# # Start-up phase: transposed and normalised input built in half-sequence pieces, with a new PSUM bank layout and a new order of work on the scalar and vector engines

A Trainium2 kernel in raw Bass, reviewed for correctness before it was run.

## The reference

~~~python
import jax, jax.numpy as jnp
from jax import lax
import numpy as np
D_MODEL = 1024
BATCH = 1
SEQ = 512
DEPTH = 1
CHUNK = 64
Q_BLOCK = 64
ROPE_THETA = 500000.0
EPS = 1e-6
A_HEADS = 8
A_HEAD_DIM = 64
A_WIDTH = A_HEADS * A_HEAD_DIM
IDX_HEADS = 16
IDX_DIM = 64
TOPK_MAX = 256
B_HEADS = 4
B_HEAD_DIM = 128
B_WIDTH = B_HEADS * B_HEAD_DIM
CONV_WIDTH = 4
IN_SIZES = (
    A_WIDTH, A_WIDTH, A_WIDTH, A_WIDTH,
    IDX_HEADS * IDX_DIM, IDX_DIM, IDX_HEADS,
    B_WIDTH, B_WIDTH, B_WIDTH, B_WIDTH, B_WIDTH,
    B_HEADS, B_HEADS,
    D_MODEL, D_MODEL,
)
N_IN = sum(IN_SIZES)
kernel_name = 'hybrid_dsa_mlstm_gated_merge'
def rmsnorm(x, g):
    x32 = x.astype(jnp.float32)
    y = x32 * lax.rsqrt(jnp.mean(x32 * x32, axis=-1, keepdims=True) + EPS)
    return (y * g.astype(jnp.float32)).astype(x.dtype)
def head_norm(x, g):
    shp = x.shape
    x32 = x.astype(jnp.float32).reshape(shp[:-1] + (B_HEADS, B_HEAD_DIM))
    mu = jnp.mean(x32, axis=-1, keepdims=True)
    var = jnp.mean(jnp.square(x32 - mu), axis=-1, keepdims=True)
    y = ((x32 - mu) * lax.rsqrt(var + EPS)).reshape(shp)
    return (y * g.astype(jnp.float32)).astype(x.dtype)
def partial_rope(x, pos):
    d = x.shape[-1]
    rd = d // 4
    half = rd // 2
    inv = ROPE_THETA ** (-(jnp.arange(half, dtype=jnp.float32) * 2.0 / rd))
    ang = pos.astype(jnp.float32)[:, None] * inv[None, :]
    cos = jnp.cos(ang)[:, None, :]
    sin = jnp.sin(ang)[:, None, :]
    x32 = x.astype(jnp.float32)
    x1, x2, rest = x32[..., :half], x32[..., half:rd], x32[..., rd:]
    out = jnp.concatenate([x1 * cos - x2 * sin, x1 * sin + x2 * cos, rest], axis=-1)
    return out.astype(x.dtype)
def causal_conv(u, w, b):
    K = w.shape[0]
    S = u.shape[1]
    up = jnp.pad(u, ((0, 0), (K - 1, 0), (0, 0)))
    return sum(up[:, j:j + S] * w[j] for j in range(K)) + b
def dsa_attention(q, k, v, qi, ki, wi, k_sel):
    Bsz, S, H, Dh = q.shape
    nblk = S // Q_BLOCK
    kchunk = jnp.arange(S) // CHUNK
    ki32 = ki.astype(jnp.float32)
    def blocks(a):
        return jnp.moveaxis(a.reshape((Bsz, nblk, Q_BLOCK) + a.shape[2:]), 1, 0)
    qpos = jnp.arange(S).reshape(nblk, Q_BLOCK)
    def one_block(args):
        q_b, qi_b, wi_b, pos_b = args
        s_idx = jnp.einsum('bthd,bsd->bths', qi_b.astype(jnp.float32), ki32) * (IDX_DIM ** -0.5)
        score = jnp.einsum('bth,bths->bts', wi_b.astype(jnp.float32), jax.nn.relu(s_idx))
        qchunk = pos_b // CHUNK
        admissible = kchunk[None, :] <= qchunk[:, None]
        score = jnp.where(admissible[None], score, -jnp.inf)
        _, idx = lax.top_k(score, k_sel)
        valid = (idx // CHUNK) <= qchunk[None, :, None]
        k_g = jax.vmap(lambda kb, ib: kb[ib])(k, idx)
        v_g = jax.vmap(lambda vb, ib: vb[ib])(v, idx)
        logits = jnp.einsum('bthd,btjhd->bthj', q_b.astype(jnp.float32),
                            k_g.astype(jnp.float32)) * (Dh ** -0.5)
        logits = jnp.where(valid[:, :, None, :], logits, -jnp.inf)
        p = jax.nn.softmax(logits, axis=-1)
        out = jnp.einsum('bthj,btjhd->bthd', p, v_g.astype(jnp.float32))
        return out.astype(q.dtype)
    out = lax.map(one_block, (blocks(q), blocks(qi), blocks(wi), qpos))
    return jnp.moveaxis(out, 0, 1).reshape(Bsz, S, H * Dh)
def mlstm_chunkwise(q, k, v, log_i, log_f):
    Bsz, H, S, dk = q.shape
    dv = v.shape[-1]
    nc = S // CHUNK
    def to_chunks(a):
        a = a.astype(jnp.float32)
        return jnp.moveaxis(a.reshape((Bsz, H, nc, CHUNK) + a.shape[3:]), 2, 0)
    xs = (to_chunks(q), to_chunks(k), to_chunks(v), to_chunks(log_i), to_chunks(log_f))
    causal = jnp.tril(jnp.ones((CHUNK, CHUNK), dtype=bool))
    def step(carry, xc):
        C, n, m = carry
        qc, kc, vc, li, lf = xc
        b = jnp.cumsum(lf, axis=-1)
        D = jnp.where(causal, b[..., :, None] - b[..., None, :] + li[..., None, :], -jnp.inf)
        m_inter = b + m[..., None]
        m_t = jnp.maximum(m_inter, jnp.max(D, axis=-1))
        w_inter = jnp.exp(m_inter - m_t)
        P = jnp.exp(D - m_t[..., None])
        s_qk = jnp.einsum('bhtd,bhsd->bhts', qc, kc) * P
        num = (w_inter[..., None] * jnp.einsum('bhtd,bhde->bhte', qc, C)
               + jnp.einsum('bhts,bhse->bhte', s_qk, vc))
        den = w_inter * jnp.einsum('bhtd,bhd->bht', qc, n) + jnp.sum(s_qk, axis=-1)
        h = num / jnp.maximum(jnp.abs(den), jnp.exp(-m_t))[..., None]
        b_L = b[..., -1]
        g = b_L[..., None] - b + li
        m_new = jnp.maximum(b_L + m, jnp.max(g, axis=-1))
        decay = jnp.exp(b_L + m - m_new)
        wk = jnp.exp(g - m_new[..., None])
        C_new = decay[..., None, None] * C + jnp.einsum('bhs,bhsd,bhse->bhde', wk, kc, vc)
        n_new = decay[..., None] * n + jnp.einsum('bhs,bhsd->bhd', wk, kc)
        return (C_new, n_new, m_new), h
    init = (jnp.zeros((Bsz, H, dk, dv), jnp.float32),
            jnp.zeros((Bsz, H, dk), jnp.float32),
            jnp.zeros((Bsz, H), jnp.float32))
    _, hs = lax.scan(step, init, xs)
    return jnp.moveaxis(hs, 0, 2).reshape(Bsz, H, S, dv)
def setup_inputs(seed: int = 0) -> dict:
    key = jax.random.key(seed)
    ks = jax.random.split(key, 12)
    f32 = jnp.float32
    x = jax.random.normal(ks[0], (BATCH, SEQ, D_MODEL), f32)
    norm_g = 1.0 + 0.05 * jax.random.normal(ks[1], (DEPTH, D_MODEL), f32)
    w_in = jax.random.normal(ks[2], (DEPTH, D_MODEL, N_IN), f32) * D_MODEL ** -0.5
    conv_w = jax.random.normal(ks[3], (DEPTH, CONV_WIDTH, 2 * B_WIDTH), f32) * CONV_WIDTH ** -0.5
    conv_b = 0.02 * jax.random.normal(ks[4], (DEPTH, 2 * B_WIDTH), f32)
    b_igate = 0.1 * jax.random.normal(ks[5], (DEPTH, B_HEADS), f32)
    b_fgate = 3.0 + 3.0 * jax.random.uniform(ks[6], (DEPTH, B_HEADS), f32)
    head_norm_g = 1.0 + 0.05 * jax.random.normal(ks[7], (DEPTH, B_WIDTH), f32)
    w_branch_a = jax.random.normal(ks[8], (DEPTH, A_WIDTH, D_MODEL), f32) * A_WIDTH ** -0.5
    w_branch_b = jax.random.normal(ks[9], (DEPTH, B_WIDTH, D_MODEL), f32) * B_WIDTH ** -0.5
    w_out = jax.random.normal(ks[10], (DEPTH, D_MODEL, D_MODEL), f32) * D_MODEL ** -0.5
    final_norm_g = 1.0 + 0.05 * jax.random.normal(ks[11], (D_MODEL,), f32)
    return {'x': x, 'norm_g': norm_g, 'w_in': w_in, 'conv_w': conv_w, 'conv_b': conv_b,
            'b_igate': b_igate, 'b_fgate': b_fgate, 'head_norm_g': head_norm_g,
            'w_branch_a': w_branch_a, 'w_branch_b': w_branch_b, 'w_out': w_out,
            'final_norm_g': final_norm_g}
def reference(x, norm_g, w_in, conv_w, conv_b, b_igate, b_fgate, head_norm_g,
              w_branch_a, w_branch_b, w_out, final_norm_g):
    Bsz, S, _ = x.shape
    pos = jnp.arange(S)
    k_sel = min(TOPK_MAX, S // 4)
    offsets = np.cumsum(IN_SIZES)[:-1]
    for l in range(DEPTH):
        h = rmsnorm(x, norm_g[l])
        (a_q, a_k, a_v, a_z, i_q, i_k, i_w,
         b_q, b_k, b_v, b_z, b_o, b_i, b_f, g_a, g_b) = jnp.split(h @ w_in[l], offsets, axis=-1)
        q_a = partial_rope(a_q.reshape(Bsz, S, A_HEADS, A_HEAD_DIM), pos)
        k_a = partial_rope(a_k.reshape(Bsz, S, A_HEADS, A_HEAD_DIM), pos)
        v_a = a_v.reshape(Bsz, S, A_HEADS, A_HEAD_DIM)
        q_i = partial_rope(i_q.reshape(Bsz, S, IDX_HEADS, IDX_DIM), pos)
        k_i = partial_rope(i_k[:, :, None, :], pos)[:, :, 0]
        w_i = i_w * IDX_HEADS ** -0.5
        o_a = dsa_attention(q_a, k_a, v_a, q_i, k_i, w_i, k_sel)
        y_a = (o_a * jax.nn.silu(a_z)) @ w_branch_a[l]
        qk_b = jax.nn.silu(causal_conv(jnp.concatenate([b_q, b_k], axis=-1), conv_w[l], conv_b[l]))
        q_b, k_b = jnp.split(qk_b, 2, axis=-1)
        def heads(t):
            return t.reshape(Bsz, S, B_HEADS, B_HEAD_DIM).transpose(0, 2, 1, 3)
        log_i = (b_i + b_igate[l]).astype(jnp.float32).transpose(0, 2, 1)
        log_f = jax.nn.log_sigmoid((b_f + b_fgate[l]).astype(jnp.float32)).transpose(0, 2, 1)
        cell = mlstm_chunkwise(heads(q_b), heads(k_b) * B_HEAD_DIM ** -0.5, heads(b_v), log_i, log_f)
        cell = cell.transpose(0, 2, 1, 3).reshape(Bsz, S, B_WIDTH).astype(x.dtype)
        h_b = head_norm(jax.nn.sigmoid(b_o) * cell, head_norm_g[l])
        y_b = (h_b * jax.nn.silu(b_z)) @ w_branch_b[l]
        merged = jax.nn.sigmoid(g_a) * y_a + jax.nn.sigmoid(g_b) * y_b
        x = x + merged @ w_out[l]
    return rmsnorm(x, final_norm_g)
_drawn_inputs = setup_inputs
def setup_inputs(seed=0):
    import zlib
    import numpy as np
    out = dict(_drawn_inputs(seed))
    spreads = {}
    factors = {'conv_b': 8.0, 'b_igate': 8.0, 'head_norm_g': 3.752}
    for name, (base, spread) in spreads.items():
        noise = np.random.default_rng([zlib.crc32(name.encode()), seed]).standard_normal(out[name].shape)
        drawn = base * np.exp(spread * noise) if base else spread * noise
        out[name] = __import__('jax').numpy.asarray(drawn.astype(out[name].dtype))
    for name, factor in factors.items():
        out[name] = (out[name] * factor).astype(out[name].dtype)
    return out
~~~

## The kernel before

This version passed the check below.

Parts that the change does not touch are left out, as marked.

~~~python
from contextlib import ExitStack
import concourse.bass as bass
from concourse import mybir
ALU = mybir.AluOpType
ACT = mybir.ActivationFunctionType
F32 = mybir.dt.float32
F32R = mybir.dt.float32r
P = 128
D_MODEL = 1024
SEQ = 512
CHUNK = 64
EPS = 1e-6
A_HEADS, A_DIM = 8, 64
IDX_HEADS, IDX_DIM = 16, 64
B_HEADS, B_DIM = 4, 128
CONV_WIDTH = 4
TOPK = min(256, SEQ // 4)
ROPE_THETA = 500000.0
ROT = A_DIM // 4
HALF = ROT // 2
WIDTH = 512
TILES = SEQ // P
KT = D_MODEL // P
KW = WIDTH // P
SIZES = (("aq", 512), ("ak", 512), ("av", 512), ("az", 512), ("iq", 1024), ("ik", 64), ("iw", 16),
         ("bq", 512), ("bk", 512), ("bv", 512), ("bz", 512), ("bo", 512), ("bi", 4), ("bf", 4),
         ("ga", 1024), ("gb", 1024))
COL = {}
N_IN = 0
# ... lines 30 to 32 left out
SMALL_A = IDX_DIM + IDX_HEADS
SMALL = SMALL_A + 2 * B_HEADS
GROUPS = ("iq0", "iq1", "aq", "ak", "bq", "bk", "bv", "av", "bo", "bz", "az")
GROUP_COL = {"iq0": COL["iq"], "iq1": COL["iq"] + WIDTH, **{n: COL[n] for n in GROUPS[2:]}}
CHAN_GROUPS = ("bq", "bk")
UNITS = [("small", 0)] + [(g, j) for g in GROUPS for j in ((3, 2, 1) if g in ("iq0", "iq1") else range(TILES))]
UNIT = {u: n for n, u in enumerate(UNITS)}
N_IQ = 6
STAGED = [u for u in UNITS if u[0] in ("iq0", "iq1", "aq", "ak")]
SLOT = 1024
N_SMALL_SLOTS = 1
GATE0 = N_SMALL_SLOTS + 4 * len(GROUPS)
OUT0 = GATE0 + 3 * KT
N_SLOTS = OUT0 + KT
DVE_SLOTS = (0, OUT0 + 2, OUT0 + 4, OUT0 + 6, OUT0 + 7)
RAW = 3
LAST_PLACE = OUT0 + KT - 2
LATE0 = OUT0 + KT - 3
SPLIT = 7
RELUS = 4
def group_slot(g):
    return N_SMALL_SLOTS + 4 * GROUPS.index(g)
SCORES = [(i, h) for i in (3, 2, 1) for h in range(IDX_HEADS)]
ATTN = [(i, h) for i in range(TILES) for h in range(A_HEADS)]
def first_quarter(g):
    return 4 * [u[0] for u in UNITS].index(g)
def score_place(s):
    return first_quarter("iq1") + 4 + (4 * s) // 5
def attn_place(s):
    return first_quarter("bo") + 7 + s
SPLIT_AT = {attn_place(A_HEADS * i - 6) if i else attn_place(-3): i for i in range(TILES)}
def plan():
# ... lines 65 to 72 left out
    put(first["iq1"] + 3, "gate_cols")
    for n, u in enumerate(STAGED):
        put(4 * UNIT[u] + 4 + 2, "stage_chan", n)
    for s in range(len(SCORES)):
# ... lines 77 to 79 left out
        put(p, "decay_rows", h)
        put(p, "qk_b", h, 0)
        put(p + 1, "qk_b", h, 1)
        put(p + 2, "qk_b", h, 2)
        put(p + 3, "qk_b", h, 3)
        for i in range(TILES):
            put(p + 4 + i, "pv_b", h, i)
    for p in range(len(ATTN) + 4):
        q = attn_place(p)
        if p >= 4:
            put(q, "pv_a", p - 4)
        if 2 <= p < len(ATTN) + 2:
            put(q, "probs_chan", p - 2)
        if p < len(ATTN):
            put(q, "qk_a", p)
    for j in range(TILES):
        put(first["bz"] + 4 * j + 7, "out_b_chan", j)
        if j < TILES - 1:
            put(first["az"] + 4 * j + 6, "out_a_chan", j)
    return at, first
SIDE, FIRST = plan()
OUT_UNITS = [(i, s, slice(s * WIDTH, (s + 1) * WIDTH)) for i in range(TILES) for s in range(2)][:-1] + \
    [(TILES - 1, 1, slice(WIDTH, WIDTH + WIDTH // 2)), (TILES - 1, 2, slice(WIDTH + WIDTH // 2, 2 * WIDTH))]
LAST_SIDE = ("out_a_chan", TILES - 1)
RING_OF = {"small_tok": "tr", "ik_chan": "tr", "gate_rows": "tr", "gate_cols": "tr", "stage_chan": "tr",
           "decay_rows": "tr", "probs_chan": "tr", "out_a_chan": "tr", "out_b_chan": "tr",
           "score": "q", "qk_b": "q", "qk_a": "q", "pv_b": "o", "pv_a": "o"}
def fills():
    n = {"tr": 0, "q": 0, "o": 0}
    last = {}
    bank, before, order = {}, {}, {}
    for job in [job for p in sorted(SIDE) for job in SIDE[p]] + [LAST_SIDE]:
        order[job] = len(order)
        ring = RING_OF[job[0]]
        if job[0] == "pv_a" and ATTN[job[1]][1]:
            bank[job] = bank[("pv_a", job[1] - 1)]
            before[job] = None
        else:
            bank[job] = n[ring] % 2
            before[job] = last.get((ring, bank[job]))
            n[ring] += 1
        last[(ring, bank[job])] = job
    return bank, before, order
BANK, BEFORE, ORDER = fills()
OUT_ORDER = sorted([("out_a_chan", j) for j in range(TILES)] + [("out_b_chan", j) for j in range(TILES)],
                   key=ORDER.get)
ROUNDS = TOPK // 8
# ... lines 127 to 139 left out
TOPK_AT = round_plan()
NO_KEY = -3.0e38
TAKEN = -3.3e38
BETWEEN = -3.15e38
MASKED = -1.0e30
def hybrid_kernel(nc, x, norm_g, w_in, conv_w, conv_b, b_igate, b_fgate, head_norm_g,
                  w_branch_a, w_branch_b, w_out, final_norm_g, ident_d, rope_d, out):
    ctx = ExitStack()
    with ctx:
        def sem(name):
            return ctx.enter_context(nc.semaphore(name))
# ... lines 151 to 218 left out
        PACKED = P * TILES * (TILES + 1) // 2
# ... lines 220 to 244 left out
        U_LEN = SEQ + CONV_WIDTH
# ... lines 246 to 251 left out
        w_late = [at(f"w_late{n}", [P, SLOT], F32, place)
                  for n, place in enumerate((z_a + 16384, z_a + 20480, z_h + 8192))]
        x_norm = at("x_norm", [P, TILES, D_MODEL], F32, z_f)
        iq_parts = at("iq_parts", [P, 2, IDX_HEADS // 2, 3 * P], F32R, z_f)
        assert z_g1 == z_f + 16384
        qk_b = at("qk_b", [P, 2 * B_HEADS, SEQ], F32, z_f)
        ob_hi = at("ob_hi", [P, KW, SEQ], F32R, z_f)
        ob_lo = at("ob_lo", [P, KW, SEQ], F32R, z_f + 8192)
        v_b = at("v_b", [P, TILES, B_HEADS, B_DIM + 1], F32, z_g1)
        o_a = at("o_a", [P, TILES, WIDTH], F32, z_g1)
        cell = at("cell", [P, TILES, B_HEADS, B_DIM + 1], F32, z_g2)
        sig = at("sig", [P, 2, 2, WIDTH], F32, z_g1)
        prod = at("prod", [P, 2, 2, WIDTH], F32, z_g2)
        x_again = at("x_again", [P, TILES, D_MODEL], F32, z_hhi)
        final_row = at("final_row", [P, D_MODEL], F32, z_a + 8192)
        w_last = [at("w_last_hi", [P, SLOT], F32R, z_a), at("w_last_lo", [P, SLOT], F32R, z_a + 4096)]
        y_tok = at("y_tok", [P, 2, D_MODEL], F32, z_hlo)
        y_norm = at("y_norm", [P, 2, D_MODEL], F32, z_hlo + 8192)
        square = at("square", [P, 2, WIDTH], F32, z_g1)
        pj = [ctx.enter_context(nc.psum_tensor(f"pj{b}", [P, WIDTH], F32)) for b in range(2)]
        tr = [ctx.enter_context(nc.psum_tensor(f"tr{b}", [P, WIDTH], F32)) for b in range(2)]
        qb = [ctx.enter_context(nc.psum_tensor(f"qb{b}", [P, WIDTH], F32)) for b in range(2)]
        ob = [ctx.enter_context(nc.psum_tensor(f"ob{b}", [P, WIDTH], F32)) for b in range(2)]
        start_banks = [pj[0], pj[1], tr[0], tr[1], qb[0], qb[1], ob[0], ob[1]]
        BANKS = {"tr": tr, "q": qb, "o": ob}
        x_in = [sem(f"x_in{j}") for j in range(TILES)]
        const_in = sem("const_in")
        late_in = sem("late_in")
        norm_row_in = sem("norm_row_in")
        final_row_in = sem("final_row_in")
        x_again_in = sem("x_again_in")
        raw_in = [sem(f"raw_in{r}") for r in range(RAW + N_SLOTS - LATE0)]
        hi_made = sem("hi_made")
        lo_by_pool = sem("lo_by_pool")
        lo_by_dve = sem("lo_by_dve")
        slot_used = sem("slot_used")
        x_squared = sem("x_squared")
        x_root = sem("x_root")
        x_scaled = sem("x_scaled")
        x_turned = sem("x_turned")
        h_hi_made = sem("h_hi_made")
        h_lo_made = sem("h_lo_made")
        unit_full = sem("unit_full")
        unit_out = sem("unit_out")
        side_done = sem("side_done")
        small_copied = sem("small_copied")
        ik_ready = sem("ik_ready")
# ... lines 299 to 381 left out
        def wait_lo(eng, n):
            if n in DVE_SLOTS:
                eng.wait_ge(lo_by_dve, DVE_SLOTS.index(n) + 1)
            else:
                eng.wait_ge(lo_by_pool, sum(1 for m in range(n + 1) if m not in DVE_SLOTS))
        def remainder(eng, n):
            eng.wait_ge(hi_made, n + 1)
            m = slot_size(n)
            hi, lo = split_slot(n)
            eng.tensor_tensor(lo[:, 0:m], raw_slot(n)[:, 0:m], hi[:, 0:m].bitcast(F32), ALU.subtract).then_inc(lo_by_dve if n in DVE_SLOTS else lo_by_pool, 1)
        def slot_size(n):
            return KT * SMALL if n == 0 else SLOT
# ... lines 394 to 397 left out
        def wait_read(eng, job):
# ... lines 399 to 426 left out
            else:
                eng.wait_ge(o_lo, OUT_ORDER.index(job) + 1)
        def wait_unit_read(eng, u):
            if u >= len(UNITS) + 2 * KT:
# ... lines 431 to 439 left out
        def wait_slot_used(eng, n):
            if n < N_SMALL_SLOTS:
                eng.wait_ge(unit_full, 1)
            elif n < GATE0:
# ... lines 444 to 446 left out
                else:
                    eng.wait_ge(unit_full, max(u for u, v in enumerate(UNITS) if v[0] == GROUPS[g]) + 1)
            elif n < OUT0:
                c, q = divmod(n - GATE0, 3)
# ... lines 451 to 546 left out
        def _(pool):
# ... lines 548 to 565 left out
            for u, (g, j) in enumerate(UNITS):
# ... lines 567 to 577 left out
                if g == "bz":
                    if j == 0:
                        pool.wait_ge(norm_row_in, 16)
                    pool.wait_ge(zt_made, j + 1)
                    pool.tensor_tensor(gated[:, j % 2, :], gated[:, j % 2, :], norm_b_row[:, :], ALU.mult)\
                        .then_inc(zg_scaled, 1)
            for c in range(KT):
                for n in range(GATE0 + 3 * (c + 1), GATE0 + 3 * (c + 2)):
                    if n not in DVE_SLOTS:
                        remainder(pool, n)
                if c == KT - 1:
                    for n in range(OUT0 + 3, N_SLOTS):
                        if n not in DVE_SLOTS:
                            remainder(pool, n)
                pool.wait_ge(m_hi_made, c + 1)
                pool.tensor_tensor(m_lo[:, c, :], prod[:, c % 2, 0, :], m_hi[:, c, :].bitcast(F32), ALU.subtract)\
                    .then_inc(m_lo_made, 1)
        @block.scalar
        def _(act):
            steps = [0]
            def link(ins):
                steps[0] += 1
                ins.then_inc(act_step, 1)
                act.wait_ge(act_step, steps[0])
            act.dma_start(ident[:, :], ident_d).then_inc(const_in, 16)
            act.dma_start(norm_col[:, :], norm_g).then_inc(const_in, 16)
            act.wait_ge(eps_made, 1)
            link(act.activation(rstd[:, 0:1], eps_col[:, 0:1], ACT.Sqrt))
            for j in range(TILES):
                act.wait_ge(x_in[j], 16)
                act.activation(x_norm[:, j, :], x_tok[:, j, :], ACT.Square, accum_out=sumsq[:, j:j + 1])\
                    .then_inc(x_squared, 1)
                act.wait_ge(x_squared, j + 1)
                act.activation(rstd[:, j:j + 1], sumsq[:, j:j + 1], ACT.Sqrt, bias=eps_col[:, 0:1],
                               scale=1.0 / D_MODEL).then_inc(x_root, 1)
            def round_slot(n):
                act.wait_ge(raw_in[raw_place(n)], raw_count(n))
                if n == LAST_PLACE:
                    act.wait_ge(branch_full, 2 * KT - 1)
                elif slot_before(n) is not None:
                    wait_slot_used(act, slot_before(n))
                m = slot_size(n)
                act.activation(split_slot(n)[0][:, 0:m], raw_slot(n)[:, 0:m], ACT.Copy).then_inc(hi_made, 1)
            round_slot(0)
            act.wait_ge(const_in, 32)
            for k in range(KT):
                act.wait_ge(x_turned, k + 1)
                act.activation(h_hi[:, k, :], start_banks[k][:, :], ACT.Copy, scale=norm_col[:, k:k + 1])\
                    .then_inc(h_hi_made, 1)
                if k in (1, 4, 7):
                    round_slot(1 + k // 3)
            round_slot(4)
            def job_side(job):
                kind = job[0]
                if kind == "ik_chan":
                    wait_full(act, job)
                    act.activation(ik_hi[:, :], bank_of(job)[:, :], ACT.Copy).then_inc(ik_hi_made, 1)
                elif kind == "small_tok":
                    act.wait_ge(gate_in, 1)
                    link(act.activation(gate_t[:, :, :], gate_t[:, :, :], ACT.Exp, scale=-1.0))
                    act.activation(gate_t[:, :, :], gate_t[:, :, :], ACT.Ln, bias=one_col[:, 0:1])\
                        .then_inc(gate_ln, 1)
                elif kind == "gate_cols":
                    act.wait_ge(gate_tok_made, 1)
                    act.activation(en_m[:, :, :], gate_tok[:, 1, :, :], ACT.Exp).then_inc(en_made, 1)
                elif kind == "stage_chan" and STAGED[job[1]][0] == "aq":
                    j = STAGED[job[1]][1]
                    wait_full(act, job)
                    act.activation(q_a[:, :, j * P:(j + 1) * P],
                                   bank_of(job)[:, :].rearrange("p (b t) -> p b t", t=P), ACT.Copy)\
                        .then_inc(q_a_turned, 1)
                elif kind == "stage_chan":
# ... lines 650 to 652 left out
                    for e in range(2):
                        src, hi, _ = part(job, e)
                        act.activation(hi, src, ACT.Copy).then_inc(part_hi_made, 1)
                elif kind == "score":
                    s = job[1]
# ... lines 658 to 662 left out
                    act.activation(relu[:, s % RELUS, 0:w], bank_of(job)[:, 0:w], ACT.Relu,
                                   scale=float(IDX_DIM) ** -0.5).then_inc(relu_made, 1)
                elif kind == "qk_b":
                    h, j = job[1:]
# ... lines 667 to 693 left out
            def evacuate(u):
# ... lines 695 to 698 left out
                if g == "small":
                    act.activation(small_chan[:, :], src[0:SMALL, :], ACT.Copy).then_inc(done, 1)
                elif g in ("iq0", "iq1", "aq", "ak"):
                    n = STAGED.index((g, j))
                    if n >= 2:
                        old = ("stage_chan", n - 2)
                        wait_full(act, old)
                    act.activation(stage[:, n % 2, :], src[:, :], ACT.Copy).then_inc(done, 1)
                elif g in CHAN_GROUPS:
                    b = j + (0 if g == "bq" else B_HEADS)
# ... lines 709 to 722 left out
                elif g == "av":
                    act.activation(v_a[:, j, :], src[:, :], ACT.Copy).then_inc(done, 1)
                else:
                    n = 4 * ("bo", "bz", "az").index(g) + j
                    if 2 <= n < 2 + TILES:
                        act.wait_ge(bo_scaled, n - 1)
                    elif n >= 2 + TILES:
                        act.wait_ge(zt_made, n - 1 - TILES)
                    act.activation(gate_ring[n % 2][:, :], src[:, :], ACT.Tanh, scale=0.5).then_inc(gate_t_made, 1)
            def split_queries(i):
                if i == 0:
# ... lines 734 to 769 left out
            for c in range(KT):
                for n in range(GATE0 + 3 * (c + 1), GATE0 + 3 * (c + 2)):
                    round_slot(n)
                for s in range(2):
                    if c == KT - 1:
                        round_slot(OUT0 + 3 + s)
                    u = len(UNITS) + 2 * c + s
                    act.wait_ge(unit_full, u + 1)
# ... lines 778 to 784 left out
                if c == KT - 1:
                    for n in range(OUT0 + 5, N_SLOTS):
                        round_slot(n)
                act.wait_ge(merged, c + 1)
                act.activation(m_hi[:, c, :], prod[:, c % 2, 0, :], ACT.Copy).then_inc(m_hi_made, 1)
            for m, (i, piece, cols) in enumerate(OUT_UNITS):
                width = cols.stop - cols.start
                act.wait_ge(y_added, m + 1)
                if m >= 2:
                    act.wait_ge(y_squared, m - 1)
                act.activation(square[:, m % 2, 0:width], y_tok[:, i % 2, cols], ACT.Square,
                               accum_out=out_sq[:, i, piece:piece + 1]).then_inc(y_squared, 1)
                if cols.stop == D_MODEL:
                    act.wait_ge(y_squared, m + 1)
                    act.wait_ge(y_ms, i + 1)
                    act.activation(out_rstd[:, i:i + 1], out_sq[:, i, piece:piece + 1], ACT.Sqrt,
                                   bias=out_ms[:, i:i + 1], scale=1.0 / D_MODEL).then_inc(y_root, 1)
                    act.wait_ge(y_rstd, i + 1)
                    act.wait_ge(y_gained, m + 1)
                    half = y_norm[:, i % 2, WIDTH:D_MODEL]
                    act.activation(half, half, ACT.Copy, scale=out_rstd[:, i:i + 1]).then_inc(y_scaled_act, 1)
                    act.wait_ge(y_scaled_act, i + 1)
                    act.dma_start(out.rearrange("(t p) d -> p t d", p=P)[:, i, WIDTH:D_MODEL], half)\
                        .then_inc(stored[i % 2], 16)
        @block.vector
        def _(dve):
            steps = [0]
            def link(ins):
                steps[0] += 1
                ins.then_inc(dve_step, 1)
                dve.wait_ge(dve_step, steps[0])
            for j in range(TILES):
                dve.wait_ge(x_root, j + 1)
                link(dve.reciprocal(rstd[:, j:j + 1], rstd[:, j:j + 1]))
                dve.tensor_scalar(x_norm[:, j, :], x_tok[:, j, :], rstd[:, j:j + 1], None, ALU.mult)\
                    .then_inc(x_scaled, 1)
            remainder(dve, 0)
            dve.wait_ge(const_in, 32)
            for k in range(KT):
                dve.wait_ge(h_hi_made, k + 1)
                dve.scalar_tensor_tensor(out=h_lo[:, k, :], in0=start_banks[k][:, :], scalar=norm_col[:, k:k + 1],
                                         in1=h_hi[:, k, :].bitcast(F32), op0=ALU.mult, op1=ALU.subtract)\
                    .then_inc(h_lo_made, 1)
            dve.wait_ge(late_in, 16 * 5)
            def rotate(dst, src, tmp, cos, sin):
                link(dve.tensor_tensor(tmp[..., 0:HALF], src[..., HALF:ROT], sin[..., 0:HALF], ALU.mult))
                link(dve.tensor_tensor(tmp[..., HALF:ROT], src[..., 0:HALF], sin[..., HALF:ROT], ALU.mult))
                link(dve.tensor_tensor(dst[..., 0:ROT], src[..., 0:ROT], cos, ALU.mult))
                return dve.tensor_tensor(dst[..., 0:ROT], dst[..., 0:ROT], tmp, ALU.add)
            def absolute(dst, src):
                return dve.scalar_tensor_tensor(out=dst, in0=src, scalar=-1.0, in1=src, op0=ALU.mult, op1=ALU.max)
            def small(job):
                wait_full(dve, job)
                dve.tensor_copy(small_tok[:, :, :],
                                bank_of(job)[:, 0:TILES * SMALL].rearrange("p (t n) -> p t n", n=SMALL))\
                    .then_inc(small_copied, 1)
                dve.wait_ge(small_copied, 1)
                link(dve.tensor_tensor(gate_x[:, :, :], small_tok[:, :, SMALL_A:SMALL],
                                       gate_bias[:, :].unsqueeze(1).to_broadcast([P, TILES, 2 * B_HEADS]), ALU.add))
                absolute(gate_t[:, :, :], gate_x[:, :, B_HEADS:2 * B_HEADS]).then_inc(gate_in, 1)
                link(rotate(small_tok[:, :, 0:ROT], small_tok[:, :, 0:ROT], small_t[:, :, :],
                            rope[:, :, 0, :], rope[:, :, 1, :]))
                link(dve.tensor_copy(ik_twice[:, :, 0:IDX_DIM], small_tok[:, :, 0:IDX_DIM]))
                dve.tensor_copy(ik_twice[:, :, IDX_DIM:P], small_tok[:, :, 0:IDX_DIM]).then_inc(ik_ready, 1)
                dve.tensor_scalar(idx_w[:, :, :], small_tok[:, :, IDX_DIM:SMALL_A], float(IDX_HEADS) ** -0.5,
                                  None, ALU.mult)
                link(dve.tensor_copy(gate_l[:, :, 0:B_HEADS], gate_x[:, :, 0:B_HEADS]))
                link(dve.tensor_scalar(gate_l[:, :, B_HEADS:], gate_x[:, :, B_HEADS:], 0.0, None, ALU.min))
            def forget_log():
                dve.wait_ge(gate_ln, 1)
                dve.tensor_tensor(gate_l[:, :, B_HEADS:], gate_l[:, :, B_HEADS:], gate_t[:, :, :], ALU.subtract)\
                    .then_inc(gate_logs, 1)
            def rows(job):
# ... lines 858 to 861 left out
                ones = one_col[0:B_HEADS, 0:1].to_broadcast([B_HEADS, SEQ])
                dve.tensor_tensor_scan(f_row[:, :], ones, bank_of(lf)[0:B_HEADS, :], 0.0, ALU.mult, ALU.add)\
                    .then_inc(rows_read, 1)
                dve.wait_ge(rows_read, 1)
                dve.tensor_tensor(a_row[:, :], bank_of(li)[0:B_HEADS, :], f_row[:, :], ALU.subtract)\
                    .then_inc(rows_read, 1)
                dve.wait_ge(rows_read, 2)
                link(dve.tensor_tensor_scan(nm_row[:, :], a_row[:, :], a_row[:, :], 0.0, ALU.max, ALU.max))
                link(dve.tensor_scalar(neg_m_hi[:, :], nm_row[:, :], -1.0, None, ALU.mult))
                link(dve.scalar_tensor_tensor(out=neg_m_lo[:, :], in0=nm_row[:, :], scalar=-1.0,
                                              in1=neg_m_hi[:, :].bitcast(F32), op0=ALU.mult, op1=ALU.subtract))
                dve.tensor_copy(head_row[:, :], ident[0:B_HEADS, 0:B_HEADS])
                dve.scalar_tensor_tensor(out=nm_row[:, :], in0=nm_row[:, :], scalar=-1.0, in1=f_row[:, :],
                                         op0=ALU.mult, op1=ALU.subtract).then_inc(rows_ready, 1)
            def score_step(job):
                s = job[1]
# ... lines 878 to 912 left out
            def job_side(job):
# ... lines 914 to 926 left out
                elif kind == "stage_chan" and STAGED[job[1]][0] != "aq":
                    for e in range(2):
                        src, hi, lo = part(job, e)
                        dve.wait_ge(part_hi_made, 2 * part_unit(job) + e + 1)
                        dve.tensor_tensor(lo, src, hi.bitcast(F32), ALU.subtract).then_inc(part_lo_made, 1)
                elif kind == "score":
                    score_step(job)
                elif kind == "qk_b":
# ... lines 935 to 941 left out
                    dve.scalar_tensor_tensor(out=sp[:, h % 2, packed(j):packed(j) + w], in0=bank_of(job)[:, 0:w],
                                             scalar=float(B_DIM) ** -0.5, in1=decay[:, e % 2, 0:w],
                                             op0=ALU.mult, op1=ALU.mult).then_inc(sp_made, 1)
                elif kind == "qk_a":
                    s = job[1]
# ... lines 947 to 983 left out
            def split_queries(i):
                for e in range(2):
# ... lines 986 to 988 left out
                    dve.tensor_tensor(q_lo[same, i % 2, :, :], q_a[same, :, i * P:(i + 1) * P], hi.bitcast(F32),
                                      ALU.subtract).then_inc(q_lo_made, 1)
            def cell_scale():
                wait_read(dve, ("pv_b", B_HEADS - 1, TILES - 1))
# ... lines 993 to 1037 left out
            def unit_rest(u):
# ... lines 1039 to 1048 left out
                elif g == "bz":
                    ring = gated[:, j % 2, :].rearrange("p (h d) -> p h d", d=B_DIM)
                    dve.wait_ge(zg_scaled, j + 1)
                    dve.wait_ge(b_normed, j + 1)
                    dve.tensor_tensor(ring, ring, cell[:, j, :, 0:B_DIM], ALU.mult).then_inc(gated_made, 1)
                elif g == "az":
                    ring = gated[:, (TILES + j) % 2, :]
                    dve.wait_ge(zt_made, TILES + j + 1)
                    dve.tensor_tensor(ring, ring, o_a[:, j, :], ALU.mult).then_inc(gated_made, 1)
            for u in range(len(UNITS)):
                for q in range(4):
# ... lines 1060 to 1070 left out
            for c in range(KT):
# ... lines 1072 to 1089 left out
                dve.tensor_tensor(prod[:, c % 2, 0, :], prod[:, c % 2, 0, :], prod[:, c % 2, 1, :], ALU.add)\
                    .then_inc(merged, 1)
            remainder(dve, OUT0 + 7)
            dve.wait_ge(x_again_in, 16)
            dve.wait_ge(final_row_in, 16)
            for m, (i, piece, cols) in enumerate(OUT_UNITS):
                width = cols.stop - cols.start
                if cols.stop == D_MODEL:
                    dve.wait_ge(y_squared, m)
                    if piece == 2:
                        link(dve.tensor_tensor(out_sq[:, i, 0:1], out_sq[:, i, 0:1], out_sq[:, i, 1:2], ALU.add))
                    dve.tensor_scalar(out_ms[:, i:i + 1], out_sq[:, i, 0:1], 1.0 / D_MODEL, EPS, ALU.mult, ALU.add)\
                        .then_inc(y_ms, 1)
                dve.wait_ge(unit_full, len(UNITS) + 2 * KT + m + 1)
                if piece == 0 and i >= 2:
                    dve.wait_ge(y_scaled, i - 1)
                    dve.wait_ge(y_scaled_act, i - 1)
                    dve.wait_ge(stored[i % 2], 32)
                dve.tensor_tensor(y_tok[:, i % 2, cols], pj[out_bank(m)][:, 0:width], x_again[:, i, cols], ALU.add)\
                    .then_inc(y_added, 1)
                dve.wait_ge(y_added, m + 1)
                ins = dve.tensor_tensor(y_norm[:, i % 2, cols], y_tok[:, i % 2, cols], final_row[:, cols], ALU.mult)
                ins.then_inc(y_gained, 1)
                if cols.stop == D_MODEL:
                    dve.wait_ge(y_root, i + 1)
                    dve.reciprocal(out_rstd[:, i:i + 1], out_rstd[:, i:i + 1]).then_inc(y_rstd, 1)
                    dve.wait_ge(y_rstd, i + 1)
                    dve.wait_ge(y_gained, m + 1)
                    dve.tensor_scalar(y_norm[:, i % 2, 0:WIDTH], y_norm[:, i % 2, 0:WIDTH], out_rstd[:, i:i + 1], None,
                                      ALU.mult).then_inc(y_scaled, 1)
        @block.tensor
        def _(pe):
            def three(bank, a, b, first, last):
                (a_hi, a_lo), (b_hi, b_lo) = a, b
                pe.matmul(bank, a_hi, b_hi, start=first, stop=False)
                pe.matmul(bank, a_hi, b_lo, start=False, stop=False)
                return pe.matmul(bank, a_lo, b_hi, start=False, stop=last)
            def w_part(n, a, b):
                hi, lo = split_slot(n)
                return hi[:, a:b], lo[:, a:b]
            def h_part(k, a, b):
                return h_hi[:, k, a:b], h_lo[:, k, a:b]
            pe.wait_ge(const_in, 32)
            for j in range(TILES):
                pe.wait_ge(x_scaled, j + 1)
                for k in range(KT):
                    ins = pe.transpose(start_banks[k][:, j * P:(j + 1) * P], x_norm[:, j, k * P:(k + 1) * P], ident[:, :])
                    if j == TILES - 1:
                        ins.then_inc(x_turned, 1)
            def side(job):
                kind = job[0]
                bank = bank_of(job)
                if BEFORE[job] is not None:
                    wait_read(pe, BEFORE[job])
                if kind == "small_tok":
                    wait_unit_read(pe, 0)
                    for j in range(TILES):
                        ins = pe.transpose(bank[:, j * SMALL:(j + 1) * SMALL], small_chan[:, j * P:(j + 1) * P],
                                           ident[0:SMALL, 0:SMALL])
                elif kind == "ik_chan":
                    pe.wait_ge(ik_ready, 1)
                    for j in range(TILES):
                        ins = pe.transpose(bank[:, j * P:(j + 1) * P], ik_twice[:, j, :], ident[:, :])
                elif kind == "gate_rows":
                    pe.wait_ge(gate_logs, 1)
                    c = job[1] * B_HEADS
                    for j in range(TILES):
                        ins = pe.transpose(bank[0:B_HEADS, j * P:(j + 1) * P], gate_l[:, j, c:c + B_HEADS], ident[:, :])
                elif kind == "gate_cols":
                    pe.wait_ge(rows_ready, 1)
                    for a, row in enumerate((a_row, nm_row)):
                        for j in range(TILES):
                            c = (a * TILES + j) * B_HEADS
                            ins = pe.transpose(bank[:, c:c + B_HEADS], row[:, j * P:(j + 1) * P],
                                               ident[0:B_HEADS, 0:B_HEADS])
                elif kind == "stage_chan":
                    n = job[1]
                    pe.wait_ge(rotated, n + 1)
                    for b in range(4):
                        ins = pe.transpose(bank[:, b * P:(b + 1) * P], stage[:, n % 2, b * P:(b + 1) * P], ident[:, :])
                elif kind == "score":
                    s = job[1]
# ... lines 1172 to 1175 left out
                    if s in (0, 8, 24, 40):
                        wait_read(pe, ("stage_chan", STAGED.index(("iq0" if h < 8 else "iq1", i))))
                    queries = iq_parts[:, h % 2, h // 2, (i - 1) * P:i * P]
                    pe.matmul(bank[:, 0:w], queries, ik_hi[:, 0:w], start=True, stop=False)
# ... lines 1180 to 1200 left out
                elif kind == "qk_a":
# ... lines 1202 to 1209 left out
                    e, b = h % 2, h // 2
                    r = slice(e * A_DIM, (e + 1) * A_DIM)
                    pe.matmul(bank[:, 0:w], q_twice[:, i % 2, e, b, :], k_parts[:, e, b, 0:w], start=True, stop=False)
                    ins = pe.matmul(bank[:, 0:w], q_lo[r, i % 2, b, :], k_parts[r, e, b, 0:w], start=False, stop=True)
                elif kind == "probs_chan":
                    s = job[1]
                    pe.wait_ge(probs_made, s + 1)
                    for j in range(ATTN[s][0] + 1):
                        ins = pe.transpose(bank[:, j * P:(j + 1) * P], probs[:, s % 2, j * P:(j + 1) * P], ident[:, :])
                elif kind == "pv_a":
                    s = job[1]
                    i, h = ATTN[s]
                    wait_read(pe, ("probs_chan", s))
                    for j in range(i + 1):
                        ins = pe.matmul(bank[:, h * A_DIM:(h + 1) * A_DIM], probs_t[:, s % 2, j * P:(j + 1) * P],
                                        v_a[:, j, h * A_DIM:(h + 1) * A_DIM], start=(j == 0), stop=(j == i))
                elif kind in ("out_a_chan", "out_b_chan"):
                    pe.wait_ge(gated_made, OUT_ORDER.index(job) + 1)
                    ring = gated[:, OUT_ORDER.index(job) % 2, :]
                    for b in range(KW):
                        ins = pe.transpose(bank[:, b * P:(b + 1) * P], ring[:, b * P:(b + 1) * P], ident[:, :])
                ins.then_inc(side_done, 1)
            for u, (g, j) in enumerate(UNITS):
                bank = pj[u % 2]
                if u >= 2:
                    wait_unit_read(pe, u - 2)
                if g == "small":
                    wait_lo(pe, 0)
                    for k in range(KT):
                        pe.wait_ge(h_lo_made, k + 1)
                        ins = three(bank[0:SMALL, :], w_part(0, k * SMALL, (k + 1) * SMALL), h_part(k, 0, SEQ),
                                    k == 0, k == KT - 1)
                    ins.then_inc(unit_full, 1)
                    continue
                units = [v for v in UNITS if v[0] == g]
                for q in range(4):
                    n = group_slot(g) + q
                    if (g, j) == units[0]:
                        wait_lo(pe, n)
                    for k in (2 * q, 2 * q + 1):
                        c = (k % 2) * WIDTH
                        if g in CHAN_GROUPS:
                            a, b = w_part(n, c + j * P, c + (j + 1) * P), h_part(k, 0, SEQ)
                        else:
                            a, b = h_part(k, j * P, (j + 1) * P), w_part(n, c, c + WIDTH)
                        ins = three(bank[:, :], a, b, k == 0, k == KT - 1)
                    if q == 3:
                        ins.then_inc(unit_full, 1)
                    elif (g, j) == units[-1]:
                        ins.then_inc(slot_used, 1)
                    for job in SIDE.get(4 * u + q, []):
                        side(job)
            for c in range(KT):
# ... lines 1263 to 1274 left out
                if c == 0:
                    pe.wait_ge(o_lo, 2 * TILES)
                for s, (hi, lo) in enumerate(((ob_hi, ob_lo), (oa_hi, oa_lo))[::-1]):
                    if c >= 2:
                        pe.wait_ge(sig_used, 2 * (c - 2) + s + 1)
# ... lines 1280 to 1283 left out
                    ins.then_inc(branch_full, 1)
            for m, (i, piece, cols) in enumerate(OUT_UNITS):
                wait_unit_read(pe, len(UNITS) + 2 * KT + m - 2)
                t = slice(i * P, (i + 1) * P)
# ... lines 1288 to 1295 left out
_INS = ["x", "norm_g", "w_in", "conv_w", "conv_b", "b_igate", "b_fgate", "head_norm_g",
# ... lines 1297 to 1303 left out
def kernel(**inputs):
# ... lines 1305 to 1309 left out
    def give(name, a):
        arrays[name] = a
        args.append(nc.dram_tensor(name, a.shape, mybir.dt.from_np(a.dtype), kind="ExternalInput").ap())
# ... lines 1313 to 1323 left out
    args.append(nc.dram_tensor("out_0", (SEQ, D_MODEL), F32, kind="ExternalOutput").ap())
# ... lines 1325 to 1328 left out
~~~

## The change

The change lets the split of the normalised input into high and low parts begin once the first two token tiles are transposed, instead of after all four. The transposes of tiles 0 and 1 go to the first four PSUM banks and those of tiles 2 and 3 to the last four, two feature blocks per bank. The scalar and vector engines then work through 16 half-width pieces in `START_ORDER`. The first weight slot's rounding moves in between, so both engines have work while the second half is transposed.

~~~diff
--- before.py
+++ after.py
@@ -97,8 +97,10 @@
         if j < TILES - 1:
             put(first["az"] + 4 * j + 6, "out_a_chan", j)
     return at, first
 SIDE, FIRST = plan()
+START_ORDER = [(k, 0) for k in range(4)] + [kh for k in range(4) for kh in ((k, 1), (k + 4, 0))] + \
+    [(k, 1) for k in range(4, KT)]
 OUT_UNITS = [(i, s, slice(s * WIDTH, (s + 1) * WIDTH)) for i in range(TILES) for s in range(2)][:-1] + \
     [(TILES - 1, 1, slice(WIDTH, WIDTH + WIDTH // 2)), (TILES - 1, 2, slice(WIDTH + WIDTH // 2, 2 * WIDTH))]
 LAST_SIDE = ("out_a_chan", TILES - 1)
 RING_OF = {"small_tok": "tr", "ik_chan": "tr", "gate_rows": "tr", "gate_cols": "tr", "stage_chan": "tr",
@@ -273,8 +275,14 @@
         qb = [ctx.enter_context(nc.psum_tensor(f"qb{b}", [P, WIDTH], F32)) for b in range(2)]
         ob = [ctx.enter_context(nc.psum_tensor(f"ob{b}", [P, WIDTH], F32)) for b in range(2)]
         start_banks = [pj[0], pj[1], tr[0], tr[1], qb[0], qb[1], ob[0], ob[1]]
         BANKS = {"tr": tr, "q": qb, "o": ob}
+        def start_cols(k, j):
+            at = (k % 2) * 2 * P + (j % 2) * P
+            return start_banks[j // 2 * KT // 2 + k // 2], at
+        def start_half(k, half):
+            bank, at = start_cols(k, 2 * half)
+            return bank[:, at:at + 2 * P]
         x_in = [sem(f"x_in{j}") for j in range(TILES)]
         const_in = sem("const_in")
         late_in = sem("late_in")
         norm_row_in = sem("norm_row_in")
@@ -617,16 +625,17 @@
                 elif slot_before(n) is not None:
                     wait_slot_used(act, slot_before(n))
                 m = slot_size(n)
                 act.activation(split_slot(n)[0][:, 0:m], raw_slot(n)[:, 0:m], ACT.Copy).then_inc(hi_made, 1)
-            round_slot(0)
             act.wait_ge(const_in, 32)
-            for k in range(KT):
-                act.wait_ge(x_turned, k + 1)
-                act.activation(h_hi[:, k, :], start_banks[k][:, :], ACT.Copy, scale=norm_col[:, k:k + 1])\
-                    .then_inc(h_hi_made, 1)
-                if k in (1, 4, 7):
-                    round_slot(1 + k // 3)
+            for m, (k, half) in enumerate(START_ORDER):
+                act.wait_ge(x_turned, half * KT + k + 1)
+                if m == 4:
+                    round_slot(0)
+                act.activation(h_hi[:, k, half * 2 * P:(half + 1) * 2 * P], start_half(k, half), ACT.Copy,
+                               scale=norm_col[:, k:k + 1]).then_inc(h_hi_made, 1)
+                if m in (7, 12, 15):
+                    round_slot(1 + (7, 12, 15).index(m))
             round_slot(4)
             def job_side(job):
                 kind = job[0]
                 if kind == "ik_chan":
@@ -817,14 +826,16 @@
                 dve.wait_ge(x_root, j + 1)
                 link(dve.reciprocal(rstd[:, j:j + 1], rstd[:, j:j + 1]))
                 dve.tensor_scalar(x_norm[:, j, :], x_tok[:, j, :], rstd[:, j:j + 1], None, ALU.mult)\
                     .then_inc(x_scaled, 1)
-            remainder(dve, 0)
             dve.wait_ge(const_in, 32)
-            for k in range(KT):
-                dve.wait_ge(h_hi_made, k + 1)
-                dve.scalar_tensor_tensor(out=h_lo[:, k, :], in0=start_banks[k][:, :], scalar=norm_col[:, k:k + 1],
-                                         in1=h_hi[:, k, :].bitcast(F32), op0=ALU.mult, op1=ALU.subtract)\
+            for m, (k, half) in enumerate(START_ORDER):
+                if m == 4:
+                    remainder(dve, 0)
+                dve.wait_ge(h_hi_made, m + 1)
+                cols = slice(half * 2 * P, (half + 1) * 2 * P)
+                dve.scalar_tensor_tensor(out=h_lo[:, k, cols], in0=start_half(k, half), scalar=norm_col[:, k:k + 1],
+                                         in1=h_hi[:, k, cols].bitcast(F32), op0=ALU.mult, op1=ALU.subtract)\
                     .then_inc(h_lo_made, 1)
             dve.wait_ge(late_in, 16 * 5)
             def rotate(dst, src, tmp, cos, sin):
                 link(dve.tensor_tensor(tmp[..., 0:HALF], src[..., HALF:ROT], sin[..., 0:HALF], ALU.mult))
@@ -1132,10 +1143,11 @@
             pe.wait_ge(const_in, 32)
             for j in range(TILES):
                 pe.wait_ge(x_scaled, j + 1)
                 for k in range(KT):
-                    ins = pe.transpose(start_banks[k][:, j * P:(j + 1) * P], x_norm[:, j, k * P:(k + 1) * P], ident[:, :])
-                    if j == TILES - 1:
+                    bank, at = start_cols(k, j)
+                    ins = pe.transpose(bank[:, at:at + P], x_norm[:, j, k * P:(k + 1) * P], ident[:, :])
+                    if j % 2 == 1:
                         ins.then_inc(x_turned, 1)
             def side(job):
                 kind = job[0]
                 bank = bank_of(job)
@@ -1235,9 +1247,9 @@
                     wait_unit_read(pe, u - 2)
                 if g == "small":
                     wait_lo(pe, 0)
                     for k in range(KT):
-                        pe.wait_ge(h_lo_made, k + 1)
+                        pe.wait_ge(h_lo_made, max(START_ORDER.index((k, half)) for half in range(2)) + 1)
                         ins = three(bank[0:SMALL, :], w_part(0, k * SMALL, (k + 1) * SMALL), h_part(k, 0, SEQ),
                                     k == 0, k == KT - 1)
                     ins.then_inc(unit_full, 1)
                     continue
~~~

## The check

The check is the build for the chip, then a run in the instruction-level simulator with its race detector on. The run must end, and the outputs must be finite and agree with the reference within bounds. The ways it can end:

A. it passes
B. a data race: two accesses to the same memory (SBUF, PSUM or DRAM) that nothing orders, a PSUM bank conflict among them
C. a semaphore race: a wait that different increments can meet, or an increment or clear that is not ordered with a wait and can change what the wait sees
D. deadlock or hang: instructions wait on each other for ever, whether the build finds the cycle, the simulator stops, or the run times out
E. NaN or inf turns up in an output or on the way
F. wrong values: finite, but they differ from the reference by more than the check allows
G. a read of memory that was never written or still holds another tile's data, or an access out of bounds
H. the build refuses the kernel: no space, an operand or instruction that the hardware rules do not allow, or a check of the builder such as low-precision accumulation
I. the chip stops the program with an error

## The review, before the run

**Layout.** `j // 2 * KT // 2 + k // 2` evaluates to `4*(j//2) + k//2`, and `at` is `256*(k%2) + 128*(j%2)`. Half 0 fills banks 0 to 3 and half 1 fills banks 4 to 7. Each bank holds two `k` values, in columns 0:256 and 256:512. `start_half` returns exactly the two tiles of one half. No columns overlap and nothing runs past 512. The local name `at` shadows the allocator only inside its own function.

**Counts.** `START_ORDER` has 4 + 8 + 4 = 16 distinct pairs.
- `x_turned` now rises 16 times: 1 to 8 at `j == 1` and 9 to 16 at `j == 3`. The wait `half * KT + k + 1` matches the increment of the piece being read.
- `h_hi_made` and `h_lo_made` each rise 16 times in list order on one engine, and DVE waits for `m + 1`.
- PE waits for the later of the two halves of `k`: 5, 7, 9, 11, 13, 14, 15, 16. These rise monotonically, and each covers all 512 columns of `h_part(k, 0, SEQ)`.

**Reuse of banks.** The small unit writes `pj[0]`, which is start bank 0 and holds (0,0) and (1,0). Its first matmul waits for `h_lo_made` ≥ 5, past positions 0 and 1, so both reads are finished. Bank 1 and all later banks are written only after the wait for 16. Safe.

**Deadlock.** ACT needs `x_turned` ≥ 9 before `round_slot(0)`. That needs DVE's fourth scaling, which precedes everything new on DVE. `remainder(dve, 0)` needs `hi_made` ≥ 1, which ACT produces before position 4. Slots are still rounded in the order 0 to 4. Before the change, ACT already finished every `x_in` wait before `round_slot(0)`, so no new cycle with the loads appears.

**Numerics and uninitialised reads.** The arithmetic per element is unchanged. Every half that is read has been written by its two transposes.

**Sharing of a bank between engines.** This is the place that deserves the least trust. Previously a bank held one `k`. ACT read it only after the last transpose into it, and DVE read it only after ACT had finished with it. Now a bank holds two `k` values, but the signal is still given per `k`.

- Take (0,0). ACT waits for `x_turned` ≥ 1, the increment of the transpose `j=1, k=0`. The next PE instruction, `j=1, k=1`, writes bank 0, columns 384:512. ACT may then be reading bank 0, columns 0:256.
- Nothing orders that write with that read. PE waits on nothing from ACT there, and ACT's wait does not include the second increment. The same holds for every even `k`, in both halves.
- ACT is usually late, since it squares tiles 2 and 3 first, and `round_slot(0)` delays piece (0,1). That is timing and not an ordering.
- ACT and DVE meet as well. Position 14 is (6,1) and position 15 is (7,1), both in bank 7. DVE starts (6,1) on `h_hi_made` 15 while ACT goes on to (7,1), with no wait on DVE between. Positions 0/1, 2/3 and 12/13 have the same shape.

The Trainium skill's PSUM page says that two engines on one bank and one 32-partition quadrant collide even at disjoint columns, reads against reads included. All these accesses cover all 128 partitions, so quadrants do not separate them. By contrast, the existing `stage_chan` split appears to divide a bank by partition halves, though `part` itself is not shown.

The bytes are disjoint, so a detector that compares only addresses would accept the change. One that works by bank would report the PE write against the ACT read. A fix would wait for the odd `k` of the pair before reading either piece, and would order the pieces so that ACT and DVE never share a bank.

The remaining doubt is whether an unshown line waits on `h_hi_made`, `h_lo_made` or `x_turned` with the old total of 8.

Chances: A 0.42, B 0.49, C 0.02, D 0.02, E 0.01, F 0.01, G 0.01, H 0.01, I 0.01.

Forecast: B.

## The result

The version failed with a data race.

~~~text
PsumBankConflict: PSUM bank conflict (core 0): Activation READ(pj0) and the earlier PE WRITE(pj0) both use PSUM bank 0, partitions 0-31, and nothing orders them: the earlier instruction is PE instruction #10 and engine Activation is only synchronized with PE instructions through #9. Two engines may not access one 2048-byte PSUM bank within the same 32-partition quadrant at the same time, reads included and whether or not their bytes overlap (here partitions 0-127 on PE and 0-127 on Activation): the bank is one single-ported RAM per partition and the hardware does not arbitrate. On trn2 the NEFF runs to completion and NRT reports TRAINIUM_NC_ERROR_TYPE_PSUM_COLLISION (NRT_EXEC_COMPLETED_WITH_ERR, code 1004), a colliding read can return corrupted data and a colliding Activation or DVE write is mostly dropped; measured for every pairing of a PE write, an Activation read or write and a DVE read or write in one block, clean across quadrants and across banks. Order the two with a semaphore wait, or put them on different banks. (neuron-cc's scheduler fences such pairs, in a pass concourse does not run; Tile serializes the accesses to each PSUM bank.)
Prior Instruction I-2672 :  PE Matmult out=[dt.float32@pj0_set+384:[[512, 128], [1, 128]]] in=[dt.float32@ident_54_set:[[128, 128], [1, 128]], dt.float32@x_norm_120_set+1152:[[4096, 128], [1, 128]]] start_tensor_calc=True stop_tensor_calc=True is_transpose=True tile_size=(128, 128) tile_position=(0, 0)  update:S[x_turned]++1
Current Instruction I-560 : ACT Activation wait:S[x_turned]>=1 out=[dt.float32r@h_hi_49_set:[[4096, 128], [1, 256]]] in=[dt.float32@pj0_set:[[512, 128], [1, 256]], 0, dt.float32@norm_col_56_set:[[8, 128], [1, 1]], 0] func=ActivationFunctionType.Copy  update:S[h_hi_made]++1
~~~

## The repair

A later version passed the same check. Against the failing version:

~~~diff
--- before.py
+++ after.py
@@ -92,19 +92,19 @@
             put(q, "probs_chan", p - 2)
         if p < len(ATTN):
             put(q, "qk_a", p)
     for j in range(TILES):
         put(first["bz"] + 4 * j + 7, "out_b_chan", j)
         if j < TILES - 1:
             put(first["az"] + 4 * j + 6, "out_a_chan", j)
     return at, first
 SIDE, FIRST = plan()
-START_ORDER = [(k, 0) for k in range(4)] + [kh for k in range(4) for kh in ((k, 1), (k + 4, 0))] + \
+START_ORDER = [(0, 0), (1, 0), (4, 0), (2, 0), (0, 1), (3, 0), (1, 1), (5, 0), (2, 1), (6, 0), (3, 1), (7, 0)] + \
     [(k, 1) for k in range(4, KT)]
 OUT_UNITS = [(i, s, slice(s * WIDTH, (s + 1) * WIDTH)) for i in range(TILES) for s in range(2)][:-1] + \
     [(TILES - 1, 1, slice(WIDTH, WIDTH + WIDTH // 2)), (TILES - 1, 2, slice(WIDTH + WIDTH // 2, 2 * WIDTH))]
 LAST_SIDE = ("out_a_chan", TILES - 1)
 RING_OF = {"small_tok": "tr", "ik_chan": "tr", "gate_rows": "tr", "gate_cols": "tr", "stage_chan": "tr",
            "decay_rows": "tr", "probs_chan": "tr", "out_a_chan": "tr", "out_b_chan": "tr",
            "score": "q", "qk_b": "q", "qk_a": "q", "pv_b": "o", "pv_a": "o"}
 def fills():
     n = {"tr": 0, "q": 0, "o": 0}
@@ -271,20 +271,19 @@
         y_norm = at("y_norm", [P, 2, D_MODEL], F32, z_hlo + 8192)
         square = at("square", [P, 2, WIDTH], F32, z_g1)
         pj = [ctx.enter_context(nc.psum_tensor(f"pj{b}", [P, WIDTH], F32)) for b in range(2)]
         tr = [ctx.enter_context(nc.psum_tensor(f"tr{b}", [P, WIDTH], F32)) for b in range(2)]
         qb = [ctx.enter_context(nc.psum_tensor(f"qb{b}", [P, WIDTH], F32)) for b in range(2)]
         ob = [ctx.enter_context(nc.psum_tensor(f"ob{b}", [P, WIDTH], F32)) for b in range(2)]
         start_banks = [pj[0], pj[1], tr[0], tr[1], qb[0], qb[1], ob[0], ob[1]]
         BANKS = {"tr": tr, "q": qb, "o": ob}
         def start_cols(k, j):
-            at = (k % 2) * 2 * P + (j % 2) * P
-            return start_banks[j // 2 * KT // 2 + k // 2], at
+            return start_banks[j // 2 * KT // 2 + k % (KT // 2)], k // (KT // 2) * 2 * P + j % 2 * P
         def start_half(k, half):
             bank, at = start_cols(k, 2 * half)
             return bank[:, at:at + 2 * P]
         x_in = [sem(f"x_in{j}") for j in range(TILES)]
         const_in = sem("const_in")
         late_in = sem("late_in")
         norm_row_in = sem("norm_row_in")
         final_row_in = sem("final_row_in")
         x_again_in = sem("x_again_in")
@@ -622,19 +621,21 @@
                 act.wait_ge(raw_in[raw_place(n)], raw_count(n))
                 if n == LAST_PLACE:
                     act.wait_ge(branch_full, 2 * KT - 1)
                 elif slot_before(n) is not None:
                     wait_slot_used(act, slot_before(n))
                 m = slot_size(n)
                 act.activation(split_slot(n)[0][:, 0:m], raw_slot(n)[:, 0:m], ACT.Copy).then_inc(hi_made, 1)
             act.wait_ge(const_in, 32)
             for m, (k, half) in enumerate(START_ORDER):
-                act.wait_ge(x_turned, half * KT + k + 1)
+                act.wait_ge(x_turned, half * KT + k % (KT // 2) + KT // 2 + 1)
+                if k >= KT // 2:
+                    act.wait_ge(h_lo_made, START_ORDER.index((k - KT // 2, half)) + 1)
                 if m == 4:
                     round_slot(0)
                 act.activation(h_hi[:, k, half * 2 * P:(half + 1) * 2 * P], start_half(k, half), ACT.Copy,
                                scale=norm_col[:, k:k + 1]).then_inc(h_hi_made, 1)
                 if m in (7, 12, 15):
                     round_slot(1 + (7, 12, 15).index(m))
             round_slot(4)
             def job_side(job):
                 kind = job[0]
~~~

## Which parts matter

Each of these was run through the same check:

- only the part of the repair at lines 101 to 101 (from `START_ORDER = [(k, 0) for k in range(4)] + [kh for k in range(4) for k`) of the failing version: failed with a data race, as before
- only the part of the repair at lines 280 to 281 (from `at = (k % 2) * 2 * P + (j % 2) * P`) of the failing version: failed with a data race, as before
- only the part of the repair at lines 631 to 631 (from `act.wait_ge(x_turned, half * KT + k + 1)`) of the failing version: failed with a data race ("PsumBankConflict: PSUM bank conflict (core 0): DVE READ(pj0) and the earlier Activation READ(pj0) both use PSUM bank 0, partitions 0-31, and nothing orders them: the earlier instruction is Activation instruction #13 and engine DVE is only synchronized with Activation instructions through #12. Two engines may not access one 2048-byte PSUM bank within the same 32-partition quadrant at the same time, reads included and whether or not their bytes overlap (here partitions 0-127 on Activation and 0-127 on DVE): the bank is one single-ported RAM per partition a")
- the repair without its part at lines 101 to 101 (from `START_ORDER = [(k, 0) for k in range(4)] + [kh for k in range(4) for k`) of the failing version: failed with a data race ("PsumBankConflict: PSUM bank conflict (core 0): PE WRITE(pj0) and the earlier Activation READ(pj0) both use PSUM bank 0, partitions 0-31, and nothing orders them: the earlier instruction is Activation instruction #18 and engine PE is only synchronized with Activation instructions through #17. Two engines may not access one 2048-byte PSUM bank within the same 32-partition quadrant at the same time, reads included and whether or not their bytes overlap (here partitions 0-127 on Activation and 0-87 on PE): the bank is one single-ported RAM per partition and ")
- the repair without its part at lines 280 to 281 (from `at = (k % 2) * 2 * P + (j % 2) * P`) of the failing version: failed with a data race ("PsumBankConflict: PSUM bank conflict (core 0): DVE READ(pj0) and the earlier Activation READ(pj0) both use PSUM bank 0, partitions 0-31, and nothing orders them: the earlier instruction is Activation instruction #13 and engine DVE is only synchronized with Activation instructions through #12. Two engines may not access one 2048-byte PSUM bank within the same 32-partition quadrant at the same time, reads included and whether or not their bytes overlap (here partitions 0-127 on Activation and 0-127 on DVE): the bank is one single-ported RAM per partition a")
- the repair without its part at lines 631 to 631 (from `act.wait_ge(x_turned, half * KT + k + 1)`) of the failing version: failed with a data race, as before

## Why

The fault is that the new layout puts two feature blocks in one PSUM bank while the signals still work per block. `at = (k % 2) * 2 * P + (j % 2) * P` and `start_banks[j // 2 * KT // 2 + k // 2]` place blocks `k` and `k+1`, for even `k`, of one half in the same bank. ACT's only wait on the transposes is `act.wait_ge(x_turned, half * KT + k + 1)`.

**The reported pair.** In the message PE reads `x_norm_120_set+1152`. Since 1152 = 1024 + 128, this is the transpose `j=1, k=1`. It writes `pj0_set+384`, which matches 256 + 128. The count also fits: eight transposes for `j=0`, then `j=1, k=0` as #9 and `j=1, k=1` as #10.

ACT's read is piece (0,0): 256 columns from the start of pj0, after `S[x_turned]>=1`. That first increment comes from #9. No wait of PE before #10 depends on this read (through `x_scaled` it depends only on ACT's earlier square roots), and before the read ACT waits for no PE instruction after #9. The two use one bank on all partitions with no order between them. Their bytes are disjoint, but the rule is by bank and quadrant.

**A second conflict lies behind the first.** DVE reads (0,0) after ACT has finished it, while ACT goes on to (1,0) in the same bank without waiting for DVE. The run with only the wait part (line 631) reports this pair: ACT #13 against DVE, synchronized through #12. Counting ACT's two DMAs, nine start-up activations, then (0,0) and (1,0) gives #12 and #13. In the version before the change each `k` had its own bank, so one signal per `k` was also one per bank.

**What the repair does.**
- Lines 280 to 281 pair `k` with `k + 4` in a bank. Partners can then be apart in the order, and the new waits are written for this pairing.
- Line 631 becomes two waits. `half * KT + k % (KT // 2) + KT // 2 + 1` waits for the last transpose into the bank. For `k >= KT // 2`, the wait on `h_lo_made` holds ACT until DVE has read the partner.
- Line 101 reorders the pieces for PE. The small unit's first matmul writes pj0 after `h_lo_made` ≥ 5 under either order. The old order has (4,0) at position 5, which would need 6. The new order has it at position 2.

The run without line 101 confirms the last point. PE's write, on partitions 0-87 (the 88 rows of `SMALL`), conflicts with ACT #18 while PE is synchronized through #17. Continuing the count, `round_slot(0)` is #16, (0,1) is #17 and (4,0) is #18.

Every run that applies one part or drops one part fails with a data race, so none of the three parts can be left out of this repair as it stands. Dropping the layout part brings back the ACT/DVE message. Dropping the wait part fails as before: with `k` and `k + 4` paired, the transpose `j=1, k=4` would be the one to land in bank 0 after ACT's signal.

This is a cure: the accesses to a shared bank are now ordered by semaphores. The half-width slices, the 16 counts, the moved weight roundings and the tensor engine's `max(START_ORDER.index((k, half)) for half in range(2)) + 1` are unchanged by the repair and stand in the version that passed.

The evidence does not separate the two waits at line 631, which were tried only together. Keeping the old order and raising PE's first wait to 6 is another possible form; not run.

## On a chip

Yes, if the accesses overlap in time: the Trainium skill's PSUM page says that two engines in one bank and quadrant collide even at disjoint columns or as two reads, and the tool message says that the run then ends with code 1004 and possibly corrupted reads. The PE/ACT pair may often miss each other, because ACT squares tiles 2 and 3 first; ACT and DVE read the same bank back to back, so overlap is more likely there. No timing and no chip run is shown.

## The review in hindsight

The review's forecast was right, down to the pair of instructions. The deciding step was "but the signal is still given per `k`", followed through to the transpose `j=1, k=1` writing "bank 0, columns 384:512" after ACT's release at `x_turned` ≥ 1. It also found the ACT/DVE conflict, which the run with only the wait part later reported.

It has one small error and leaves two things open. "The same holds for every even `k`, in both halves" goes too far: (4,0) and (6,0), at positions 5 and 9, come after ACT's wait for `x_turned` ≥ 9 at position 4, which already covers every transpose of half 0. The list "Positions 0/1, 2/3 and 12/13 have the same shape" is right but names adjacent positions only: pairs such as (0,1) and (1,1), at positions 4 and 6 in bank 4, share a bank too, and no line printed for ACT's loop waits on `h_lo_made`. The proposed fix to "order the pieces so that ACT and DVE never share a bank" names no wait of ACT on DVE; with two pieces per bank the repair uses an explicit wait on `h_lo_made`.

The 0.42 for passing appears to rest on a detector that might compare only addresses. The check's own list names a PSUM bank conflict under ending B, and the PSUM page the review had just used states the rule by bank and quadrant, so there was reason to expect the detector to follow it.

## What to carry to other kernels

When a change packs two producer blocks into one PSUM bank, redo every signal per bank: check that each read is ordered against every write into the bank, not just against the writes of its own columns. Then check the two readers against each other, because reads by two engines in one bank and quadrant also need an order. Finally, check that the next writer of the bank waits for every block that now lives there; here, once `k` and `k + 4` shared a bank, the unchanged wait for 5 was enough in the repair's order but not in the old one.
